# A change to a kernel

A Trainium2 kernel in raw Bass. Each change is traced through the code before it is run; then its result is given, and at the end why.

## The inputs

From the reference program:

~~~python
D_MODEL = 1024
BATCH = 1
SEQ = 512
DEPTH = 2
N_EVEN = (DEPTH + 1) // 2
N_ODD = DEPTH // 2
D_FF = 2816
RMS_EPS = 1e-6
ROPE_THETA = 10000.0
GLA_HEADS = 4
GLA_DK = 64
GLA_DV = 128
GLA_GATE_RANK = 16
GLA_GATE_TAU = 16.0
GLA_CHUNK = 64
POOL_WINDOWS = (2, 4, 8, 16)
POOL_GROUPS = 4
POOL_GROUP_DIM = 128
POOL_DIM = POOL_GROUPS * POOL_GROUP_DIM
ATT_HEADS = 8
ATT_KV_HEADS = 2
ATT_HEAD_DIM = 128
IDX_HEADS = 4
IDX_DIM = 64
TOPK_MAX = 256
Q_BLOCK = 128
EVEN_SIZES = (GLA_HEADS * GLA_DK, GLA_HEADS * GLA_DK, GLA_HEADS * GLA_DV, GLA_HEADS * GLA_DV, GLA_GATE_RANK, POOL_DIM)
EVEN_IN = sum(EVEN_SIZES)
EVEN_SPLITS = tuple(int(s) for s in np.cumsum(EVEN_SIZES)[:-1])
EVEN_MIX = GLA_HEADS * GLA_DV + POOL_DIM
ODD_SIZES = (ATT_HEADS * ATT_HEAD_DIM, ATT_KV_HEADS * ATT_HEAD_DIM, ATT_KV_HEADS * ATT_HEAD_DIM, IDX_HEADS * IDX_DIM, IDX_DIM, IDX_HEADS)
ODD_IN = sum(ODD_SIZES)
ODD_SPLITS = tuple(int(s) for s in np.cumsum(ODD_SIZES)[:-1])
CHUNK = 64
def setup_inputs(seed=0):
    out = dict(first_inputs(seed))
    for name, value in second_inputs(seed + 1).items():
        if name != "x":
            out[name + "_2"] = value
    return out
def setup_inputs(seed=0):
    import zlib
    import numpy as np
    out = dict(_drawn_inputs(seed))
    spreads = {}
    factors = {'ffn1_norm': 3.213,
     'ffn2_norm': 4.175,
     'gla_out_norm': 14.901,
     'pool_scale': 10.645,
     'final_norm': 2.782,
     'ada_b_2': 3.18,
     'a_norm_w_2': 3.113,
     'b_qn_w_2': 8.0,
     'b_kn_w_2': 8.0}
    for name, (base, spread) in spreads.items():
        noise = np.random.default_rng([zlib.crc32(name.encode()), seed]).standard_normal(out[name].shape)
        drawn = base * np.exp(spread * noise) if base else spread * noise
        out[name] = __import__('jax').numpy.asarray(drawn.astype(out[name].dtype))
    for name, factor in factors.items():
        out[name] = (out[name] * factor).astype(out[name].dtype)
    return out
~~~

## The kernel

This version passes the check below. Parts that the changes do not touch are left out, as marked.

~~~python
from contextlib import ExitStack
import concourse.bass as bass
from concourse import mybir
ALU = mybir.AluOpType
ACT = mybir.ActivationFunctionType
AX = mybir.AxisListType
F32 = mybir.dt.float32
F32R = mybir.dt.float32r
I32 = mybir.dt.int32
P = 128
T = 512
D = 1024
KT = D // P
TT = T // P
# ... lines 15 to 24 left out
GLA_CH = T // GLA_CHUNK
# ... lines 26 to 28 left out
GDN_QK, GDN_HEADS, GDN_DH, CONV = 8, 16, 128, 4
GDN_QW, GDN_VW = GDN_QK * GDN_DH, GDN_HEADS * GDN_DH
# ... lines 31 to 34 left out
RAW, SPLIT, BANKS = 4, 4, 4
# ... lines 36 to 43 left out
GDN_B_ALL, GDN_T_ALL = 1 + (6 + 2) * GDN_QK, 1 + (6 + KT) * GDN_QK
# ... lines 45 to 66 left out
class Steps:
    def __init__(self, sem, names, lead=0):
        self.sem, self.names, self.n, self.lead = sem, list(names), len(names), lead
        self.at = {name: k + 1 + lead for k, name in enumerate(self.names)}
        assert len(self.at) == self.n
        self.next = 0
    def done(self, name):
        assert self.names[self.next % self.n] == name, (name, self.names[self.next % self.n])
        self.next += 1
        return self.sem, 1
    def after(self, name, turn=0):
        return self.sem, turn * self.n + self.at[name]
    def turns_before(self, turn):
        return self.sem, turn * self.n + self.lead
# ... lines 81 to 84 left out
def first_and_second_block(nc, a, out):
    with ExitStack() as ctx:
        def sem(name):
            return ctx.enter_context(nc.semaphore(name))
# ... lines 89 to 108 left out
        sq = [tile(f"sq{k}", 46 + k) for k in range(2)]
# ... lines 110 to 150 left out
        block_done = sem("block_done")
# ... lines 152 to 200 left out
        def split_hi(act, b, i=0, n=0, raws=None):
            raw = raw_of(b)
            act.wait_ge(*loaded(raw, i, n if raws is None else raws))
# ... lines 204 to 209 left out
        def products(pe, b, out, rhs_hi, rhs_lo, kts, first, last, i=0, n=0, part=None, parts=2, raws=None, low=None, half=None):
            if not part:
                pe.wait_ge(w_lo_done, RAW + raw_of(b) + 1 + i * (n if raws is None else raws))
            s = b % SPLIT
            for kk, kt in enumerate(kts):
                if part is not None and kk // (KT // parts) != part:
                    continue
                w = slice(kk * P, kk * P + P)
                for m, (lhs, rhs) in enumerate(((w_hi[s], rhs_hi), (w_hi[s], rhs_lo), (w_lo[s], rhs_hi))):
                    if low is not None and m == 1:
# ... lines 220 to 222 left out
            if part is None or part == parts - 1:
                mm.then_inc(block_done, 1)
            elif half is not None:
# ... lines 226 to 246 left out
        def project_pe(pe, run, b0, t0, count, r=None, begun=0):
# ... lines 248 to 256 left out
            for u in range(begun, min(count, 4)):
                if u == begun and r is not None:
# ... lines 259 to 295 left out
        def down_act(act, b0, kts, after, begun=0):
# ... lines 297 to 313 left out
        def down_dve(dve, b0, t0, kts, scale, after=None, begun=0):
# ... lines 315 to 333 left out
        def square_of(r, k):
            return sq_w[0] if r == 7 and k == KT - 3 else sq[k % 2] if k else sumsq
# ... lines 336 to 355 left out
        def sums_pool(pool, r):
            for k in range(1, sums_of(r) + 1):
# ... lines 358 to 360 left out
                pool.tensor_tensor(sumsq[:], sumsq[:], sq[k % 2][:], ALU.add).then_inc(sum_added, 1)
# ... lines 362 to 373 left out
        def rest_pe(pe, r):
            pe.wait_ge(squared, KT * (r + 1))
            for t in range(TT):
                mm = pe.matmul(bank[4][:, t:t + 1], sq[1][:, t * P:t * P + P], ones[:, 0:1], start=False, stop=True, skip_group_check=True)
# ... lines 378 to 434 left out
            def after(k):
                fold_hi(act, gain, k, ready, count0)
                square_act(act, r, k, ready, count0)
            return after
        def fold_dve(dve, gain, run, ready, count0):
            def after(k):
                dve.wait_ge(ready, count0 + k)
                dve.wait_ge(x_hi_done, KT * run + k + 1)
                x = slice(k * T, k * T + T)
                dve.scalar_tensor_tensor(x_lo[:, x], hres[:, x], gain[:, k:k + 1], x_hi[:, x].bitcast(F32),
                                         ALU.mult, ALU.subtract).then_inc(x_ready, 1)
# ... lines 446 to 495 left out
        def ffn_sp(sp, f, wi, wo, behind=None):
            b0, _ = BASE[f"ffn{f}"]
            def own(o, i=0, n=0, raws=0):
                src = weight_cols(wi, bass.ds(i * (n // 2 * P) + o // 2 * P + o % 2 * FF, P))
                load_raw(sp, raw_of(b0 + o), src, i, raws)
            for o in range(AHEAD):
                own(o)
# ... lines 503 to 505 left out
            if turns:
                m = ADA_FFNS.index(f)
                with sp.Fori(0, turns) as i:
                    for u in range(4):
                        own(AHEAD + u, i, 4, 8)
                        load_raw(sp, raw_of(b0 + AHEAD + u) + 1, weight_cols(a["ada_w_2"][m], bass.ds(i * (4 * P) + u * P, P)), i, 8)
            o0 = AHEAD + 4 * turns
            if f in SEVEN:
                for o in range(AHEAD, 2 * SEVEN_AT):
                    own(o)
# ... lines 516 to 519 left out
            with sp.Fori(0, (2 * FT - o0) // 4) as i:
                for u in range(4):
                    own(o0 + u, i, 4, 4)
            for o in range(o0 + (2 * FT - o0) // 4 * 4, 2 * FT):
                own(o)
# ... lines 525 to 578 left out
        def ffn_pe(pe, f, run, r, begun=0):
# ... lines 580 to 597 left out
            elif not ada_of(f):
                project_pe(pe, run, b0, t0, 2 * FT, r, begun)
            else:
                def one(o, i=0, turns=0, raws=4, column=None, part=None):
                    if column is not None:
# ... lines 603 to 658 left out
        def ffn_dve(dve, f, r, after, first=None, gain=None):
# ... lines 660 to 663 left out
            def turn(o0, raws, turn0, i, ada, taken=None):
                for s in range(2):
# ... lines 666 to 677 left out
                    if taken is not None:
                        ada_take(dve, f, s, taken, i)
# ... lines 680 to 696 left out
            elif ada_of(f):
# ... lines 698 to 1130 left out
        class Gla:
# ... lines 1132 to 1144 left out
            e_mid, e_end, e_all, end = ([gla_cols[:, (2 * k + m) * GLA_CH:(2 * k + m + 1) * GLA_CH] for m in range(2)] for k in range(4))
# ... lines 1146 to 1152 left out
            dve = Steps(sem("gla_dve"), [f"{n}{m}" for m in range(2) for n in ("la", "cum", "rel", "end")]
# ... lines 1154 to 1180 left out
        def gla_pe(pe, run, r):
# ... lines 1182 to 1228 left out
            def squares_summed(h):
                pe.wait_ge(*G.act.after(f"sq{h}"))
                pe.wait_ge(*G.dve.after(f"pw{5 - h}" if h >= 2 else f"add1{(6, 5)[h]}"))
                pe.matmul(bank[6 + h % 2][:], ones[:], G.o_sq[h % 2][:], start=True, stop=True).then_inc(*s.done(f"sum{h}"))
            def pooled(g):
                pe.wait_ge(*G.act.after(f"ln{3 - g}" if g >= 2 else f"oc{3 - g}"))
# ... lines 1235 to 1324 left out
        def gla_act(act, r, after):
# ... lines 1326 to 1343 left out
            for m in range(2):
# ... lines 1345 to 1350 left out
                act.wait_ge(*G.dve.after(f"end{m}"))
                act.activation(G.e_end[m], G.end[m], ACT.Exp, scale=tau).then_inc(*s.done(f"e_end{m}"))
# ... lines 1353 to 1370 left out
            def squares(*heads):
                for h in heads:
# ... lines 1373 to 1375 left out
                    act.activation(G.o_sq[h % 2][:], bank[4 + h % 2][:], ACT.Square).then_inc(*s.done(f"sq{h}"))
                for h in heads:
                    act.activation(G.o_n[h][:], bank[4 + h % 2][:], ACT.Copy, scale=par[:, R_GLAN + h:R_GLAN + h + 1]).then_inc(*s.done(f"oc{h}"))
            def logarithms(*heads):
                for h in heads:
                    act.wait_ge(*G.pe.after(f"sum{h}"))
                    act.activation(G.o_rs[h][:], bank[6 + h % 2][:], ACT.Ln, bias=eps_c, scale=1.0 / P).then_inc(*s.done(f"ln{h}"))
# ... lines 1383 to 1394 left out
            for h in range(4):
                act.wait_ge(*s.after(f"ln{h}"))
# ... lines 1397 to 1409 left out
        def gla_dve(dve, r, after):
            G, s = Gla, Gla.dve
            def taken(n):
                u = GLA_BLOCKS.index(n)
                split_lo(dve, G.b0 + u + AHEAD)
                dve.wait_ge(block_done, SPLIT + G.b0 + u + 1)
                out = G.a_lr if n == "a" else {"q": G.q, "k": G.k, "v": G.v, "g": G.g, "u": G.u}[n[0]][int(n[1])]
                dve.tensor_tensor(out[:], gla_bank(n)[:], rstd[:], ALU.mult).then_inc(tile_free, 1)
            folded_dve(dve, r)
            for n in ("a", "k0", "k1", "q0"):
                taken(n)
            for m in range(2):
# ... lines 1422 to 1430 left out
                dve.tensor_tensor(G.end[m], b[:, :, 63], b[:, :, 31], ALU.subtract).then_inc(*s.done(f"end{m}"))
            taken("q1")
# ... lines 1433 to 1437 left out
            for n in ("v0", "v1", "v2", "v3"):
                taken(n)
# ... lines 1440 to 1470 left out
            taken("u3")
# ... lines 1472 to 1474 left out
            taken("u2")
            masked(1)
            taken("u1")
# ... lines 1478 to 1480 left out
            taken("u0")
# ... lines 1482 to 1492 left out
            taken("g0")
            taken("g1")
            pooled(3)
            pooled(2)
            taken("g2")
# ... lines 1498 to 1500 left out
            taken("g3")
# ... lines 1502 to 1550 left out
        class Dsa:
# ... lines 1552 to 1571 left out
            pe = Steps(sem("dsa_pe"), ["sw_kk", "sw_qi0", "sw_qi1", "wt"] + [f"is{t}{h}" for t in range(1, TT) for h in range(IDX_HEADS)]
# ... lines 1573 to 1626 left out
        def dsa_pe(pe, run, r):
# ... lines 1628 to 1643 left out
            def index(t):
                for h in range(IDX_HEADS):
# ... lines 1646 to 1648 left out
                    pe.matmul(bank[4 + h][:], S.qi[h // 2][x, t * P:t * P + P], S.kk[x, :], start=True, stop=True).then_inc(*s.done(f"is{t}{h}"))
# ... lines 1650 to 1728 left out
        def dsa_act(act, r, after):
# ... lines 1730 to 1742 left out
            def relus(t):
                for h in range(IDX_HEADS):
                    act.wait_ge(*S.pe.after(f"is{t}{h}"))
# ... lines 1746 to 1799 left out
        def dsa_dve(dve, r, after):
# ... lines 1801 to 1812 left out
            def taken(u, dst):
                split_lo(dve, S.b0 + u + AHEAD)
                dve.wait_ge(block_done, SPLIT + S.b0 + u + 1)
                dve.tensor_tensor(dst[:], bank[(S.t0 + u) % BANKS][:], rstd[:], ALU.mult).then_inc(tile_free, 1)
# ... lines 1817 to 1832 left out
            first, own, upper = bank[S.t0 % BANKS], slice(0, 64), slice(64, P)
            dve.tensor_tensor(S.kk[own, :], first[own, :], rstd[own, :], ALU.mult)
            dve.tensor_tensor(S.kk[upper, :], first[own, :], rstd[own, :], ALU.mult)
            dve.tensor_tensor(S.wi[0:4, :], first[64:68, :], rstd[64:68, :], ALU.mult).then_inc(tile_free, 1)
            for u, dst in ((1, S.qi[0]), (2, S.qi[1])):
                taken(u, dst)
# ... lines 1839 to 1955 left out
        class Gdn:
# ... lines 1957 to 1959 left out
            sq, dn_off = ([tile(f"gdn_{n}{h}", k + h) for h in range(2)] for n, k in (("sq", 10), ("dn_off", 12)))
# ... lines 1961 to 1965 left out
            zs = [tile(f"gdn_zs{h}", 18 + h) for h in range(2)]
            v_tok, kdec, qdec, attnT, E, Pw, W1, W2, W3, W5 = (
                [tile(f"gdn_{n}{h}", 23 + 10 * h + k) for h in range(2)]
                for k, n in enumerate(("v_tok", "kdec", "qdec", "attnT", "E", "P", "W1_", "W2_", "W3_", "W5_")))
            T = tile("gdn_T", 43, 2)[:, :].rearrange("p (c x) -> p c x", x=P)
            XT, X, F, m, V1, F2, V, CY = Pw[0], Pw[1], W2[0], W2[1], W3[1], W5[0], W5[1], W3[0]
# ... lines 1972 to 1974 left out
            reset, last_row = W5[0], W1[1]
            rows_saved, gb_loaded, out_done, halves_begun = (sem(f"gdn_{n}") for n in ("rows_saved", "gb_loaded", "out_done", "halves_begun"))
            prep_pe = Steps(sem("gdn_prep_pe"), ["turn", "last"])
            prep_act = Steps(sem("gdn_prep_act"), ["beta", "x", "ax", "ex", "ln", "ea", "eg", "egl", "kd"])
            prep_dve = Steps(sem("gdn_prep_dve"), ["pick", "sp", "g", "cum", "last_row", "beta", "gt", "neg_eg", "negb", "diff"])
            prep_pool = Steps(sem("gdn_prep_pool"), ["gates", "ones", "reset", "zero"])
        class GdnAt:
            def __init__(self, kind, m=0):
                self.kind, self.m = kind, m
                names = {"front": "q k v0 v1", "first": "q k v0 v1 z0 z1", "mid": "q k v0 v1 Oa Ob z0 z1", "last": "z0 z1 Oa Ob", "end": "Oa Ob"}[kind].split()
                self.b = Gdn.b0 + {"front": 1, "first": 5, "mid": 11 + 8 * m, "last": 59, "end": 63}[kind]
                self.t = Gdn.t0 + {"front": 1, "first": 5, "mid": 11 + 14 * m, "last": 95, "end": 105}[kind]
                self.block = {n: self.b + k for k, n in enumerate(names)}
                outs = [x for n in names for x in ([f"O{q}" for q in range(KT)] if n == "Oa" else [] if n == "Ob" else [n])]
                self.tile = {n: self.t + k for k, n in enumerate(outs)}
            def bank(self, n):
                return bank[self.tile[n] % BANKS]
            def free(self, n, i):
                return tile_free, self.tile[n] + 1 + i * 28
            def taken(self, n, i):
                return tile_free, BANKS + self.tile[n] + 1 + i * 28
            def through(self, n, i):
                return block_done, SPLIT + self.block[n] + 1 + i * 16
        GDN_BESIDE = {
            "first": {"kt": "k0", "kk": "k1", "vt": "k2", "sel": "k3", "inv": "v00 v01 v02 v03 v10 v11", "c": "v12", "v": "v13", "y": "z00",
                      "at": "z01", "vn0": "z02", "ks1": "z03", "vn1": "z10", "ks2": "z11", "vn2": "z12", "vn3": "z13"},
            "mid": {"kt": "q0", "kk": "q1", "vt": "q2", "sel": "q3", "inv": "k0 k1 k2 k3 v00 v01 v02", "c": "v03", "f2": "v10", "v": "v11 v12", "y": "v13 O0",
                    "at": "O1", "vn0": "O2", "ds0": "O3", "ks1": "O4", "vn1": "O5", "ds1": "O6", "ks2": "O7", "vn2": "z00", "ds2": "z01",
                    "ks3": "z02", "vn3": "z03 z10", "o3": "z11 z12 z13"},
            "last": {"kt": "z00", "kk": "z01", "inv": "z02 z03 z10 z11 z12 z13", "v": "O0", "y": "O1", "at": "O2", "vn0": "O3", "ks1": "O4",
                     "vn1": "O5", "vn2": "O6", "sums": "O7"}}
        GDN_SPLITS = {"first": {"vc": "k", "f": "v0", "f2": "v1", "vn0": "z0", "end": "z1"},
                      "mid": {"start": "q", "vc": "k", "f": "v0", "f2": "v1", "vn0": "Oa", "vn3": "Ob", "end": "z0 z1"},
                      "last": {"start": "z0", "f": "z1", "f2": "Oa"}}
        GDN_LOWS = {"first": {"vc": "k", "f": "v0", "f2": "v1", "vn0": "z0", "end": "z1"},
                    "mid": {"PT": "q", "vc": "k", "f": "v0", "f2": "v1", "at": "Oa", "vn3": "Ob", "end": "z0 z1"},
                    "last": {"PT": "z0", "f": "z1", "f2": "Oa"}}
        GDN_STEPS = INV_BLOCK - 1
        GDN_EARLY = ("q", "k", "v0")
        class GdnNext:
            pe = Steps(sem("gdn_next_pe"), ["sums"])
            act = Steps(sem("gdn_next_act"), ["cw0", "cw1", "cs0", "cw2", "cs1", "sq_q", "sq_k", "cw3", "ss",
                                              "ln", "rs_k", "half_q", "rs_q", "dec_0", "dec_1", "eg_0", "eg_1"])
            act_v = Steps(sem("gdn_next_act_v"), ["cs2", "cs3"])
            dve = Steps(sem("gdn_next_dve"), [f"c{n}{u}" for u in range(4) for n in "ab"])
            pool = Steps(sem("gdn_next_pool"), both(["da", "db"]) + ["n_k", "n_q"] + both(["dn", "in", "off"]))
        class GdnOut:
# ... lines 2022 to 2028 stand in the diff
                       + ["f", "g", "c", "f2", "v", "y", "at"]
                       + [n for t in range(TT) for n in (both([f"ks{t}"]) if t else []) + both([f"vn{t}"])
                          + [f"{n}{t}_{h}" for h in range(2) for n in (["o", "ds"] if t < TT - 1 else ["o"])]]
                       + ["sums"])
            act = Steps(sem("gdn_act"), ["kc", "vc_0", "vc_1", "fa", "fb", "c", "f2a", "y", "bt", "ct"]
                        + [n for t in range(TT) for n in both([f"vn{t}"])] + both(["sq", "oc"]))
            dve = Steps(sem("gdn_dve"), both(["m", "in", "E", "at"]) + [f"{n}{k}" for k in range(GDN_STEPS) for n in ("ta", "tb")]
                        + ["P", "PT", "ga", "gb", "ha", "hb", "f2b", "va", "vb", "at"]
                        + [n for t in range(TT) for n in (both([f"r{t}"]) if t else []) + (both([f"s{t}"]) if t < TT - 1 else [])])
            pool = Steps(sem("gdn_pool"), both(["qd"]) + ["eye"] + both(["kd"]))
        def gdn_turns(eng, body):
            body(0, None, 0, GdnAt("first"))
            for i in range(GDN_QK // 2 - 1):
                for m in range(2):
                    body(i * 2 + (1 + m), i * 2 + m, i, GdnAt("mid", m))
            body(GDN_QK - 1, GDN_QK - 2, 0, GdnAt("last"))
        def gdn_gate(at, i, h):
            t = at.t - 2 + h
            return (block_done, SPLIT + at.b - 1 + h + i * 16), bank[t % BANKS], (tile_free, BANKS + t + i * 28), (tile_free, BANKS + t + 1 + i * 28)
        def gdn_odd(at):
            return {"first": 0, "mid": 1 - at.m, "last": 1}[at.kind]
        def first(h):
            return bank[(4, 7)[h]]
        def second(h):
            return bank[(5, 6)[h]]
        def t3(x):
            return x[:, :].rearrange("p (t c) -> p t c", c=P)
        def by_row(x):
            return x[:, :].rearrange("p (t c) -> p t c", t=1).to_broadcast([P, TT, P])
        def by_col(x, h):
            return x[:, bass.ds(h * TT, TT)].rearrange("p (t c) -> p t c", c=1).to_broadcast([P, TT, P])
        def gdn_sp(sp):
            G, w, wo, b0 = Gdn, a["a_w_in_2"][0], a["a_w_out_2"][0], Gdn.b0
# ... lines 2062 to 2065 left out
            def of_out(at, p, i):
                for h, n in enumerate(("Oa", "Ob")):
# ... lines 2068 to 2075 left out
            at = GdnAt("front")
            for n in ("q", "k", "v0", "v1"):
                of_pair(at, n, 0, 0)
            first = GdnAt("first")
# ... lines 2080 to 2085 left out
            def turn(j, p, i, at):
                for n in at.block:
                    if p is None and n in GDN_EARLY:
                        pass
                    elif n in ("q", "k", "v0", "v1"):
                        of_pair(at, n, j + 1, i)
                    elif n == "Oa":
                        of_out(at, p, i)
                    elif n != "Ob":
# ... lines 2095 to 2099 left out
            of_out(GdnAt("end"), GDN_QK - 1, 0)
        def gdn_pe(pe, run):
# ... lines 2102 to 2116 left out
            def of_E(r, cols):
                return lambda c: G.E[c // TT][r, (c % TT) * P + cols.start:(c % TT) * P + cols.stop]
# ... lines 2119 to 2127 left out
            def out_tile(at, i, p, q):
                pe.wait_ge(*at.free(f"O{q}", i))
                if q == 0:
                    pe.wait_ge(*GdnOut.dve.after("lo_1", p))
                out = at.bank(f"O{q}")
                for h, n in enumerate(("Oa", "Ob")):
# ... lines 2134 to 2144 left out
            def sums_next(j):
                for u, n in ((0, "q"), (1, "k")):
                    pe.wait_ge(*N.act.after(f"sq_{n}", j))
                    mm = pe.matmul(second(0)[64 * u:64 * u + 64], ones[:, 0:64], G.sq[u][:], start=True, stop=True)
# ... lines 2149 to 2151 left out
            at = GdnAt("front")
# ... lines 2153 to 2166 left out
            for part in range(4):
                project(GdnAt("first"), 0, "q", part)
            def turn(j, p, i, at):
                act, dve, pool = ((lambda n, S=S: pe.wait_ge(*S.after(n, j))) for S in (H.act, H.dve, H.pool))
                kT = G.kT[gdn_odd(at)]
                def beside(step):
                    for unit in GDN_BESIDE[at.kind].get(step, "").split():
                        if unit[0] == "O":
# ... lines 2175 to 2178 left out
                if p is not None:
# ... lines 2180 to 2182 left out
                if p is not None:
                    pe.wait_ge(*GdnOut.act.after("ln", p))
                else:
                    pe.wait_ge(*N.act.after("ss", j))
                if p is None:
# ... lines 2188 to 2190 left out
                if p is None:
# ... lines 2192 to 2266 left out
            at = GdnAt("end")
            def share(q, h, begins):
                b, out, x = at.block[("Oa", "Ob")[h]], at.bank(f"O{q}"), slice(q * P, q * P + P)
                if begins:
                    pe.wait_ge(*at.free(f"O{q}", 0))
                if q == 0:
                    pe.wait_ge(w_lo_done, RAW + raw_of(b) + 1)
                    pe.wait_ge(*GdnEnd.act.after(f"hi_{h}"))
# ... lines 2275 to 2277 left out
                if q == 0:
                    pe.wait_ge(*GdnEnd.dve.after(f"lo_{h}"))
# ... lines 2280 to 2282 left out
                elif not begins:
# ... lines 2284 to 2291 left out
        def gdn_tap(tap, u, j):
            row = R_CONV + 32 * tap
            return bass.ds((j + row) if u == 0 else (j + (row + GDN_QK)) if u == 1 else (j * 2 + (row + 2 * GDN_QK + u - 2)), 1)
# ... lines 2295 to 2297 left out
        def gdn_act(act, after):
# ... lines 2299 to 2310 left out
            act.activation(G.ax[r, :], G.ex[r, :], ACT.Ln, bias=1.0).then_inc(*s.done("ln"))
# ... lines 2312 to 2314 left out
            def conv(u, j, i, at, odd):
                act.wait_ge(*at.through(GDN_CONV[u], i))
                act.activation(gdn_conv(u, odd)[:], at.bank(GDN_CONV[u])[:], ACT.Copy, scale=par[:, gdn_tap(3, u, j)]).then_inc(*N.act.done(f"cw{u}"))
            def silu(u, i, at, odd):
                x = gdn_conv(u, odd)
                act.wait_ge(*at.taken(GDN_CONV[u], i))
                act.activation(x[:], x[:], ACT.Silu).then_inc(*(N.act if u < 2 else N.act_v).done(f"cs{u}"))
            def squares(j, odd, p=None):
                if p is not None:
                    act.wait_ge(*GdnOut.dve.after("lo_1", p))
                for u in range(2):
                    act.wait_ge(*N.act.after(f"cs{u}", j))
                    act.activation(G.sq[u][:], gdn_conv(u, odd)[:], ACT.Square).then_inc(*N.act.done(f"sq_{'qk'[u]}"))
            def sums(j):
                act.wait_ge(*N.pe.after("sums", j))
                act.activation(G.sq[1][:], second(0)[:], ACT.Copy).then_inc(*N.act.done("ss"))
            def roots(j):
                act.wait_ge(*N.act.after("ss", j))
                act.activation(G.sq[0][:], G.sq[1][:], ACT.Ln, bias=eps_qk, scale=scale_qk).then_inc(*N.act.done("ln"))
                a, b = slice(0, 64), slice(64, P)
                act.wait_ge(*N.act.after("ln", j))
                act.activation(G.sq[1][a, :], G.sq[0][b, :], ACT.Exp, scale=-0.5)
                act.activation(G.sq[1][b, :], G.sq[0][b, :], ACT.Exp, scale=-0.5).then_inc(*N.act.done("rs_k"))
                act.wait_ge(*N.act.after("rs_k", j))
                act.activation(G.sq[0][b, :], G.sq[0][a, :], ACT.Exp, scale=-0.5).then_inc(*N.act.done("half_q"))
                act.wait_ge(*N.act.after("half_q", j))
                act.activation(G.sq[0][a, :], G.sq[0][a, :], ACT.Exp, scale=-0.5).then_inc(*N.act.done("rs_q"))
# ... lines 2342 to 2347 left out
                    act.wait_ge(*N.pool.after(f"db_{h}", j))
                    act.activation(G.dec[h][:], G.dec[h][:], ACT.Exp).then_inc(*N.act.done(f"dec_{h}"))
            front = GdnAt("front")
            split(front, 0, "q")
            conv(0, 0, 0, front, 0)
            split(front, 0, "k")
            conv(1, 0, 0, front, 0)
            act.wait_ge(*G.prep_dve.after("gt"))
            act.activation(G.eg, G.g, ACT.Exp).then_inc(*s.done("eg"))
            silu(0, 0, front, 0)
            split(front, 0, "v0")
            conv(2, 0, 0, front, 0)
            silu(1, 0, front, 0)
            squares(0, 0)
            conv(3, 0, 0, front, 0)
            act.preload_act_table_set("natural_log_exp_and_others")
            sums(0)
            roots(0)
            decays(0)
            act.wait_ge(*G.prep_pe.after("last"))
            act.activation(G.egl, first(0)[:, 0:64], ACT.Exp).then_inc(*s.done("egl"))
            split(front, 0, "v1")
            split(GdnAt("first"), 0, "q")
            gate_rows(0)
            act.wait_ge(*G.prep_dve.after("diff"))
            act.activation(G.kd, G.diff, ACT.Exp).then_inc(*s.done("kd"))
            for u in (2, 3):
                silu(u, 0, front, 0)
            def spread_roots(p, O):
                a, b, own = slice(0, 64), slice(64, P), (0 if O is GdnEnd else p)
                act.wait_ge(*H.pe.after("sums", p))
                act.activation(G.W5[0][:], first(0)[:], ACT.Ln, bias=eps_c, scale=1.0 / P).then_inc(*O.act.done("ln"))
                act.wait_ge(*O.act.after("ln", own))
                act.activation(G.W5[1][a, :], G.W5[0][b, :], ACT.Exp, scale=-0.5)
# ... lines 2382 to 2392 stand in the diff
                act.activation(G.zs[h][:], src[:], ACT.Silu).then_inc(tile_free, 1)
            def high(p):
                for h in range(2):
                    act.wait_ge(*GdnOut.dve.after(f"o_{h}", p))
                    act.activation(G.o_hi[h][:], G.sq[h][:], ACT.Copy).then_inc(*GdnOut.act.done(f"hi_{h}"))
            def turn(j, p, i, at):
                pe, dve, pool, own = ((lambda n, S=S: act.wait_ge(*S.after(n, j))) for S in (H.pe, H.dve, H.pool, H.act))
                odd, more = 1 - gdn_odd(at), at.kind != "last"
                def run(step, out, src, f, **kw):
                    act.activation(out, src, f, **kw).then_inc(*H.act.done(step))
                def splits(point):
                    for n in GDN_SPLITS[at.kind].get(point, "").split():
                        split(at, i, n)
                def halves(x):
                    return x.rearrange("p (c x) -> p c x", x=INV_PART)
                if p is not None:
                    inverse_roots(p)
                pe("kt")
                run("kc", G.k_tok[:], second(0)[:], ACT.Copy)
                splits("start")
                for h in range(2):
                    pe(f"vt_{h}")
                    run(f"vc_{h}", G.v_tok[h][:], second(1 - h)[:], ACT.Copy)
                splits("vc")
                if p is not None:
                    for h in range(2):
                        gate(h, *gdn_gate(at, i, h)[:3])
                if more:
                    pool("qd_1")
                    conv(0, j + 1, i, at, odd)
                    conv(1, j + 1, i, at, odd)
                a, b = slice(0, P // 2), slice(P // 2, P)
                pe("f")
                run("fa", G.F[a, :], first(0)[a], ACT.Copy)
# ... lines 2427 to 2435 left out
                if p is not None:
# ... lines 2437 to 2445 left out
                else:
                    for h in range(2):
                        gate(h, at.through(f"z{h}", i), at.bank(f"z{h}"), (tile_free, BANKS + at.tile[f"z{h}"]))
                pe("at")
                run("ct", G.T[a, :, b], halves(first(1)[a]), ACT.Copy)
                if more:
                    sums(j + 1)
                for t in range(TT):
                    if not more and t == TT - 1:
                        act.preload_act_table_set("natural_log_exp_and_others")
                    for h in range(2):
                        pe(f"vn{t}_{h}")
                        if t >= 2:
                            pe(f"o{t - 2}_{h}")
                            pe(f"ds{t - 2}_{h}")
                        run(f"vn{t}_{h}", G.W1[h][:, (1 + t % 2) * P:(2 + t % 2) * P], first(h)[:, (t % 2) * P:(t % 2) * P + P], ACT.Copy,
                            scale=G.beta[:, bass.ds((j * 2 + h) * TT + t, 1)])
                    splits(f"vn{t}")
                    if more and t == 0:
                        for u in (2, 3):
                            silu(u, i, at, odd)
                    if more and t == 1:
                        act.preload_act_table_set("natural_log_exp_and_others")
                        roots(j + 1)
                        decays(j + 1)
                    if more and t == 2:
                        gate_rows(j + 1)
                for h in range(2):
                    pe(f"o{TT - 1}_{h}")
                    run(f"sq_{h}", G.W3[h][:], second(h)[:], ACT.Square)
                for h in range(2):
                    if more:
                        act.wait_ge(*N.pool.after("n_q", j + 1))
                    run(f"oc_{h}", G.sq[h][:], second(h)[:], ACT.Copy, scale=par[:, R_GDNN:R_GDNN + 1])
                splits("end")
            gdn_turns(act, turn)
# ... lines 2482 to 2490 stand in the diff
                after(q)
            split(end, 0, "Ob")
        def gdn_dve(dve):
            G, N, H, s = Gdn, GdnNext, GdnTurn, Gdn.prep_dve
            project_dve(dve, G.b0, G.t0, 1, lambda k, src: dve.tensor_copy(G.raw[:], src))
            for g in range(4):
                one = [P, 4, P // INV_BLOCK, INV_BLOCK]
                made = dve.tensor_copy(G.pick[g][:, :].rearrange("p (k b c) -> p k b c", k=4, c=INV_BLOCK),
                                       ident[:, :].rearrange("p (b k c) -> p k b c", k=INV_BLOCK, c=1)[:, 4 * g:4 * g + 4].to_broadcast(one))
            made.then_inc(*s.done("pick"))
            r = slice(32, 48)
            dve.wait_ge(*G.prep_act.after("ea"))
            dve.scalar_tensor_tensor(G.x[r, :], G.x[r, :], 0.0, G.ax[r, :], ALU.max, ALU.add).then_inc(*s.done("sp"))
            dve.wait_ge(*s.after("sp"))
            dve.tensor_scalar(G.x[r, :], G.x[r, :], neg_a[r, :], -1.0, ALU.mult, ALU.mult).then_inc(*s.done("g"))
            dve.wait_ge(*s.after("g"))
            dve.wait_ge(*G.prep_pool.after("reset"))
            dve.tensor_tensor_scan(G.gates[r, :], G.reset[r, :], G.x[r, :], 0.0, ALU.mult, ALU.add).then_inc(*s.done("cum"))
# ... lines 2509 to 2514 stand in the diff
                c, src = gdn_conv(u, odd), at.bank(GDN_CONV[u])
                for d, n in ((1, "a"), (2, "b"), (3, None)):
                    if d > 1:
                        dve.wait_ge(*N.dve.after(f"c{'ab'[d - 2]}{u}", j))
                    ins = dve.scalar_tensor_tensor(c[:, d:T], src[:, 0:T - d], par[:, gdn_tap(3 - d, u, j)], c[:, d:T], ALU.mult, ALU.add)
                    if n:
                        ins.then_inc(*N.dve.done(f"c{n}{u}"))
                    else:
                        ins.then_inc(tile_free, 1)
            def out_tile(at, i, p, q):
                dve.wait_ge(*(at.through("Ob", i) if q == KT - 1 else (G.out_done, p * (KT - 1) + (q + 1))))
                h = hres[:, q * T:q * T + T]
                dve.scalar_tensor_tensor(h, at.bank(f"O{q}")[:], mod[:, 2 * KT + q:2 * KT + q + 1], h, ALU.mult, ALU.add).then_inc(tile_free, 1)
            front = GdnAt("front")
            split(front, 0, "q")
            dve.wait_ge(*G.prep_pe.after("turn"))
            for n, dst, c in (("beta", G.beta, 0), ("gt", G.g, 32)):
                dve.tensor_copy(dst.rearrange("p (h t) -> p t h", t=TT),
                                bank[6][:, 0:48 * TT].rearrange("p (t x) -> p t x", x=48)[:, :, c:c + 16]).then_inc(*s.done(n))
            conv(0, 0, 0, front, 0)
            dve.wait_ge(*G.prep_act.after("eg"))
            dve.tensor_scalar(G.neg_eg, G.eg, -1.0, None, ALU.mult).then_inc(*s.done("neg_eg"))
            dve.wait_ge(*s.after("beta"))
            dve.tensor_scalar(G.negb, G.beta, -1.0, None, ALU.mult).then_inc(*s.done("negb"))
            split(front, 0, "k")
            conv(1, 0, 0, front, 0)
            split(front, 0, "v0")
            for u in (2, 3):
                conv(u, 0, 0, front, 0)
            final_norm_dve(dve)
            dve.wait_ge(*G.prep_act.after("egl"))
            dve.tensor_tensor(G.diff, first(0)[:, 0:64], G.g, ALU.subtract).then_inc(*s.done("diff"))
            split(front, 0, "v1")
            split(GdnAt("first"), 0, "q")
            def normed(p):
                for h in (1, 0):
                    dve.wait_ge(*GdnOut.act.after(f"rs_{h}", p))
                    dve.wait_ge(*H.act.after(f"oc_{h}", p))
                    dve.tensor_tensor(G.sq[h][:], G.sq[h][:], G.W5[h][:], ALU.mult).then_inc(*GdnOut.dve.done(f"on_{h}"))
            def gated(p, gates):
                for h in range(2):
                    dve.wait_ge(*GdnOut.dve.after(f"on_{h}", p))
                    dve.wait_ge(*gates[h])
                    dve.tensor_tensor(G.sq[h][:], G.sq[h][:], G.zs[h][:], ALU.mult).then_inc(*GdnOut.dve.done(f"o_{h}"))
            def low(p):
                for h in range(2):
                    dve.wait_ge(*GdnOut.act.after(f"hi_{h}", p))
                    dve.tensor_tensor(G.o_lo[h][:], G.sq[h][:], G.o_hi[h][:].bitcast(F32), ALU.subtract).then_inc(*GdnOut.dve.done(f"lo_{h}"))
            def turn(j, p, i, at):
                pe, act, pool, own = ((lambda n, S=S: dve.wait_ge(*S.after(n, j))) for S in (H.pe, H.act, H.pool, H.dve))
                odd, more = 1 - gdn_odd(at), at.kind != "last"
                def done(step):
                    return H.dve.done(step)
# ... lines 2568 to 2572 left out
                def outs(*qs):
                    if p is not None:
                        for q in qs:
                            out_tile(at, i, p, q)
                if p is not None:
# ... lines 2578 to 2582 left out
                for h in range(2):
                    own(f"m_{h}")
                    dve.tensor_reduce(G.C[:, TT * h:TT * h + TT, :], G.W1[h][:, :].rearrange("p (t b i) -> p t i b", t=TT, i=INV_BLOCK), AX.X,
                                      ALU.add).then_inc(*done(f"in_{h}"))
                for h in range(2):
                    dve.wait_ge(*N.pool.after(f"off_{h}", j))
                    tt(f"E_{h}", G.E[h][:], first(0)[:], G.dn_off[h][:], ALU.mult)
# ... lines 2590 to 2593 left out
                for k in range(GDN_STEPS):
# ... lines 2595 to 2598 left out
                    if k:
                        own(f"tb{k - 1}")
# ... lines 2601 to 2603 left out
                    own(f"ta{k}")
                    tt(f"tb{k}", G.inv[:, :, k + 1:INV_BLOCK], G.inv[:, :, k + 1:INV_BLOCK], G.tmp[:, :, 0:n], ALU.add)
                own(f"tb{GDN_STEPS - 1}")
# ... lines 2607 to 2609 left out
                own("P")
# ... lines 2611 to 2616 left out
                if more:
                    if p is not None:
                        dve.wait_ge(*gdn_gate(at, i, 1)[3])
                    conv(0, j + 1, i, at, odd)
                if p is not None:
                    gated(p, [gdn_gate(at, i, h)[3] for h in range(2)])
                pe("g")
                for n, r, src in (("ga", a, second(0)), ("gb", b, second(1))):
                    dve.tensor_copy(G.m[r, :], src[r]).then_inc(*done(n))
                for n, r, src in (("ha", a, second(0)), ("hb", b, second(1))):
                    tt(n, halves(G.V1[r, :]), halves(src[r]), eye(r), ALU.add)
                pe("f2")
                dve.tensor_copy(G.F2[b, :], first(1)[b]).then_inc(*done("f2b"))
                splits("vc")
                if p is not None:
                    low(p)
                pe("v")
                own("hb")
                for n, r, src in (("va", a, second(0)), ("vb", b, second(1))):
                    tt(n, G.V[r, :], G.V1[r, :], src[r], ALU.add)
                splits("f")
                if more:
                    conv(1, j + 1, i, at, odd)
                    conv(2, j + 1, i, at, odd)
                pe("at")
                dve.tensor_copy(G.T[a, :, a], halves(first(0)[a])).then_inc(*done("at"))
                if more:
                    conv(3, j + 1, i, at, odd)
                splits("f2")
                if not more and p is not None:
                    dve.wait_ge(tile_free, BANKS + at.tile["O0"])
                    outs(0, 1)
                splits("at")
                for t in range(TT):
                    if t:
                        for h in range(2):
                            pe(f"ks{t}_{h}")
                            x = slice(t * P, t * P + P)
                            dve.scalar_tensor_tensor(G.W1[h][:, 3 * P:4 * P], first(h)[:, 3 * P:4 * P], G.neg_eg[:, bass.ds((j * 2 + h) * TT + t, 1)],
# ... lines 2656 to 2663 stand in the diff
                        pe(f"ds{t}_{h}")
                        S, add = G.W1[h][:, 0:P], first(h)[:, 2 * P:3 * P]
                        if t:
                            own(f"s{t - 1}_{h}")
                            dve.scalar_tensor_tensor(S, S, G.egl[:, bass.ds((j * 2 + h) * TT + t, 1)], add, ALU.mult, ALU.add).then_inc(*done(f"s{t}_{h}"))
                        else:
                            dve.tensor_copy(S, add).then_inc(*done(f"s{t}_{h}"))
                    if more:
                        outs(*((1,), (3, 4), (6,), ())[t])
                    else:
                        outs(*((), (4,), (6,), ())[t])
# ... lines 2675 to 2692 stand in the diff
            split(last, 0, "Ob")
            split(end, 0, "Oa")
            for q in range(KT):
                out_tile(end, 0, p, q)
            split(end, 0, "Ob")
        def gdn_pool(pool):
            G, N, H, s = Gdn, GdnNext, GdnTurn, Gdn.prep_pool
            pool.wait_ge(x_ready, KT * 7)
            pool.memset(G.gates[:], 0.0).then_inc(*s.done("gates"))
            pool.memset(G.reset[:], 1.0).then_inc(*s.done("ones"))
            pool.wait_ge(*s.after("ones"))
            pool.memset(t3(G.reset)[:, :, 0:1], 0.0).then_inc(*s.done("reset"))
            pool.wait_ge(*s.after("reset"))
            pool.memset(G.T[P // 2:P, :, 0:P // 2], 0.0).then_inc(*s.done("zero"))
            def front(j, odd):
                pool.wait_ge(G.gb_loaded, j * 32 + 32)
                for h in range(2):
                    pool.tensor_tensor(t3(G.dec[h]), t3(G.gb[h]), by_row(not_above), ALU.add).then_inc(*N.pool.done(f"da_{h}"))
                for h in range(2):
                    pool.wait_ge(*N.pool.after(f"da_{h}", j))
                    pool.tensor_tensor(t3(G.dec[h]), t3(G.dec[h]), by_col(G.g, j * 2 + h), ALU.subtract).then_inc(*N.pool.done(f"db_{h}"))
                for u, n in ((1, "k"), (0, "q")):
                    x = gdn_conv(u, odd)
                    pool.wait_ge(*N.act.after(f"rs_{n}", j))
                    pool.tensor_tensor(x[:], x[:], G.sq[u][:], ALU.mult).then_inc(*N.pool.done(f"n_{n}"))
                for h in range(2):
                    pool.wait_ge(*N.act.after(f"dec_{h}", j))
                    pool.tensor_tensor(t3(G.dn_off[h]), t3(G.dec[h]), by_col(G.negb, j * 2 + h), ALU.mult).then_inc(*N.pool.done(f"dn_{h}"))
                for n, dst, mask in (("in", G.dn_in, in_block), ("off", G.dn_off, off_block)):
                    for h in range(2):
                        pool.wait_ge(*N.pool.after(f"dn_{h}" if n == "in" else f"in_{h}", j))
                        pool.tensor_tensor(t3(dst[h]), t3(G.dn_off[h]), by_row(mask), ALU.mult).then_inc(*N.pool.done(f"{n}_{h}"))
            pool.wait_ge(*G.prep_dve.after("negb"))
            front(0, 0)
            def turn(j, p, i, at):
# ... lines 2728 to 2730 left out
                if p is not None:
# ... lines 2732 to 2743 left out
                if at.kind != "last":
                    dve("PT" if p is None else "vb")
                    front(j + 1, 1 - gdn_odd(at))
            gdn_turns(pool, turn)
        class Fox:
# ... lines 2749 to 2754 left out
            sq, sd = ([tile(f"fox_{n}{k}", t + k) for k in range(2)] for n, t in (("sq", 31), ("sd", 33)))
            p_all, pT = [tile(f"fox_p{h}", 36 + 3 * h, 3) for h in range(2)], [tile(f"fox_pT{k}", t) for k, t in enumerate((42, 43, 47, 35, 44))]
            gated = tile("fox_gated", 46)
            act = Steps(sem("fox_act"), ["x", "ax", "ex", "ln", "high", "own_high"])
# ... lines 2759 to 2766 left out
        class FoxTurn:
            units = range(2 * TT)
            pe = Steps(sem("fox_turn_pe"), [f"s{u}" for u in units] + [f"t{u}" for u in units] + ["v"])
            act = Steps(sem("fox_turn_act"), [f"ex{u}" for u in units] + [n for u in units for n in [f"pc{u}"] + ["zs"] * (u == 5)] + ["hi"], 2 * 8 + 2)
# ... lines 2771 to 2807 left out
        def fox_next_pe(pe, n, j, m, i):
# ... lines 2809 to 2813 left out
            if n in (7, 11):
                k = (7, 11).index(n)
                pe.wait_ge(*N.act.after(f"sq_{'qk'[k]}", j))
                pe.matmul(fox_bank(m, k)[:], ones64[:], F.sq[k][:], start=True, stop=True).then_inc(*N.pe.done(f"sum_{'qk'[k]}"))
# ... lines 2818 to 2822 left out
        def fox_next_act(act, n, j, m, i, scored):
# ... lines 2824 to 2826 left out
            if n in (5, 9):
                k = (5, 9).index(n)
                act.wait_ge(*fox_taken(m, k, i))
                act.activation(F.sq[k][:], (F.q, F.k)[k][:], ACT.Square).then_inc(*N.act.done(f"sq_{'qk'[k]}"))
            if n in (8, 11):
# ... lines 2832 to 2835 left out
                act.activation(F.sd[k][:], F.sd[k][:], ACT.Exp, scale=-0.5).then_inc(*N.act.done(f"rs_{'qk'[k]}"))
# ... lines 2837 to 2854 left out
        def fox_next_dve(dve, n, j, m, i, scored):
# ... lines 2856 to 2859 left out
            def normed(k, x, row):
                n = "qk"[k]
                dve.wait_ge(*N.act.after(f"rs_{n}", j))
# ... lines 2863 to 2964 left out
        def fox_act(act, after):
# ... lines 2966 to 2969 left out
            def forget():
# ... lines 2971 to 2977 left out
                act.activation(F.ax[r, :], F.ex[r, :], ACT.Ln, bias=1.0).then_inc(*s.done("ln"))
# ... lines 2979 to 2988 left out
            def turn(j, i, m, last):
                act.preload_act_table_set("natural_log_exp_and_others")
                for n in range(16):
# ... lines 2992 to 2997 left out
                    else:
# ... lines 2999 to 3006 left out
                        if u == 5:
                            act.wait_ge(*fox_taken(m, 3, i))
                            act.activation(F.z[m][:], F.z[m][:], ACT.Silu).then_inc(*H.act.done("zs"))
# ... lines 3010 to 3013 left out
        def fox_dve(dve, after):
# ... lines 3015 to 3018 left out
            for n in range(16):
                fox_next_dve(dve, n, 0, 0, 0, None)
                if n == 8:
                    dve.wait_ge(*F.act.after("ln"))
# ... lines 3023 to 3038 left out
            def turn(j, i, m, last):
# ... lines 3040 to 3042 left out
                def gate():
                    dve.wait_ge(*H.pe.after("v", j))
                    dve.wait_ge(*H.act.after("zs", j))
# ... lines 3046 to 3256 left out
            def after(k):
                if k == KT - 1:
                    act.activation(small[:, 72 + r % 8:73 + r % 8], eps_c, ACT.Sqrt)
                act.wait_ge(tile_free, resid("fox") + k)
                x = slice(k * T, k * T + T)
                if k == KT - 1:
                    square_act(act, r, k, tile_free, resid("fox"))
                act.activation(y_T[:, x], hres[:, x], ACT.Copy, scale=gain[:, k:k + 1]).then_inc(out_normed, 1)
                if k < KT - 1:
                    square_act(act, r, k, tile_free, resid("fox"))
# ... lines 3267 to 3407 left out
~~~

## The check

Each version is built for the chip and then run in the instruction-level simulator with its race detector on. The run must end, and the outputs must be finite and agree with the reference within bounds. A version can fail by a data race, a semaphore race, a deadlock, NaN or inf, wrong values, a read of memory that it has not written, or a refusal by the build. The simulator fills memory that was never written with NaN and refuses most reads of bytes that still belong to an earlier tile.

## Change 1, to the kernel above

~~~diff
--- before.py
+++ after.py
@@ -2022,7 +2022,7 @@
             act = Steps(sem("gdn_out_act"), ["ln", "rs_1", "half_0", "rs_0"] + both(["hi"]))
             dve = Steps(sem("gdn_out_dve"), ["on_1", "on_0"] + both(["o", "lo"]))
         class GdnEnd:
-            act = Steps(sem("gdn_end_act"), ["ln", "rs_1", "half_0", "rs_0", "hi_1", "hi_0"])
+            act = Steps(sem("gdn_end_act"), ["ln", "rs_1", "half_0", "hi_1", "rs_0", "hi_0"])
             dve = Steps(sem("gdn_end_dve"), ["z_0", "z_1", "o_1", "o_0", "lo_1", "lo_0"])
         class GdnTurn:
             pe = Steps(sem("gdn_pe"), ["kt", "kk", "qk", "vt_0", "vt_1"] + [f"sel{g}" for g in range(4)]
@@ -2382,11 +2382,14 @@
                 act.activation(G.W5[1][b, :], G.W5[0][b, :], ACT.Exp, scale=-0.5).then_inc(*O.act.done("rs_1"))
                 act.wait_ge(*O.act.after("rs_1", own))
                 act.activation(G.W5[0][b, :], G.W5[0][a, :], ACT.Exp, scale=-0.5).then_inc(*O.act.done("half_0"))
+            def first_root(p, O):
+                a, own = slice(0, 64), (0 if O is GdnEnd else p)
                 act.wait_ge(*O.act.after("half_0", own))
                 act.activation(G.W5[0][a, :], G.W5[0][a, :], ACT.Exp, scale=-0.5).then_inc(*O.act.done("rs_0"))
             def inverse_roots(p):
                 O = GdnOut
                 spread_roots(p, O)
+                first_root(p, O)
             def gate(h, through, src, before):
                 act.wait_ge(*through)
                 act.wait_ge(*before)
@@ -2482,9 +2485,13 @@
             end = GdnAt("end")
             E = GdnEnd
             spread_roots(GDN_QK - 1, E)
-            for h in (1, 0):
+            def end_hi(h):
                 act.wait_ge(*E.dve.after(f"o_{h}"))
                 act.activation(G.o_hi[h][:], G.sq[h][:], ACT.Copy).then_inc(*E.act.done(f"hi_{h}"))
+            act.wait_ge(*GdnAt("last").through("Ob", 0))
+            end_hi(1)
+            first_root(GDN_QK - 1, E)
+            end_hi(0)
             split(GdnAt("last"), 0, "Ob")
             split(end, 0, "Oa")
             for q in range(KT):
@@ -2509,6 +2516,19 @@
             dve.tensor_copy(G.last_row[:, 0:P], ident[:, P - 1:P].to_broadcast([P, P])).then_inc(*s.done("last_row"))
             def split(at, i, n):
                 split_lo(dve, at.block[n] + AHEAD, i, 16)
+            p = GDN_QK - 1
+            end = GdnAt("end")
+            last = GdnAt("last")
+            E = GdnEnd
+            def scaled_gates():
+                for h in range(2):
+                    dve.wait_ge(*H.act.after(f"oc_{h}", p))
+                    dve.wait_ge(*last.taken(f"z{h}", 0))
+                    dve.tensor_tensor(G.sq[h][:], G.sq[h][:], G.zs[h][:], ALU.mult).then_inc(*E.dve.done(f"z_{h}"))
+            def scaled_share(h):
+                dve.wait_ge(*E.act.after(f"rs_{h}"))
+                dve.wait_ge(*E.dve.after(f"z_{h}"))
+                dve.tensor_tensor(G.sq[h][:], G.sq[h][:], G.W5[h][:], ALU.mult).then_inc(*E.dve.done(f"o_{h}"))
             def conv(u, j, i, at, odd):
                 dve.wait_ge(*at.through(GDN_CONV[u], i))
                 dve.wait_ge(*N.act.after(f"cw{u}", j))
@@ -2656,8 +2676,12 @@
                                                      G.v_tok[h][:, x], ALU.mult, ALU.add).then_inc(*done(f"r{t}_{h}"))
                     if more:
                         outs(*((0,), (2,), (5,), (7,))[t])
+                    elif t < TT - 1:
+                        outs(*((2,), (3,), (5,))[t])
                     else:
-                        outs(*((2,), (3,), (5,), (7,))[t])
+                        scaled_gates()
+                        scaled_share(1)
+                        outs(7)
                     for h in range(2):
                         if t == TT - 1:
                             continue
@@ -2675,18 +2699,7 @@
                     splits(f"vn{t}")
                 splits("end")
             gdn_turns(dve, turn)
-            p = GDN_QK - 1
-            end = GdnAt("end")
-            last = GdnAt("last")
-            E = GdnEnd
-            for h in range(2):
-                dve.wait_ge(*H.act.after(f"oc_{h}", p))
-                dve.wait_ge(*last.taken(f"z{h}", 0))
-                dve.tensor_tensor(G.sq[h][:], G.sq[h][:], G.zs[h][:], ALU.mult).then_inc(*E.dve.done(f"z_{h}"))
-            for h in (1, 0):
-                dve.wait_ge(*E.act.after(f"rs_{h}"))
-                dve.wait_ge(*E.dve.after(f"z_{h}"))
-                dve.tensor_tensor(G.sq[h][:], G.sq[h][:], G.W5[h][:], ALU.mult).then_inc(*E.dve.done(f"o_{h}"))
+            scaled_share(0)
             for h in (1, 0):
                 dve.wait_ge(*E.act.after(f"hi_{h}"))
                 dve.tensor_tensor(G.o_lo[h][:], G.sq[h][:], G.o_hi[h][:].bitcast(F32), ALU.subtract).then_inc(*E.dve.done(f"lo_{h}"))
~~~

### Trace

1. The diff in order.
 - `GdnEnd.act` names become `ln, rs_1, half_0, hi_1, rs_0, hi_0`.
 - On ScalarE, `spread_roots` ends at `half_0`. The write of `W5[0][a]` moves to `first_root`, and `inverse_roots` calls both.
 - The ScalarE tail adds a wait on `GdnAt("last").through("Ob", 0)`, then runs `end_hi(1)`, `first_root`, `end_hi(0)`.
 - VectorE gains `scaled_gates` and `scaled_share` (`G.sq`, `G.zs`, `G.W5`), plus `p`, `end`, `last`, `E` defined earlier.
 - In the last turn at t = 3, `outs(7)` moves behind `scaled_gates()` and `scaled_share(1)`.
 - The VectorE tail keeps only `scaled_share(0)` before the low parts.

2. Does `Steps.done` see its names in order? ScalarE issues ln 1, rs_1 2, half_0 3, hi_1 4, rs_0 5, hi_0 6, which matches the new list. For `GdnOut` the sequence stays ln, rs_1, half_0, rs_0. VectorE issues z_0, z_1 and o_1 inside the last turn, then o_0, lo_1, lo_0. The list is `"z_0", "z_1", "o_1", "o_0", "lo_1", "lo_0"`, so every assertion holds.

3. Are names and turn numbers right inside the closures? `turn(j, p, i, at)` has its own p = 6 in the last turn, while `scaled_gates` binds the outer `p = GDN_QK - 1` = 7. It therefore waits for `oc_h` of turn 7. `outs(7)` still uses the turn's p = 6, which is right because the last turn's output tiles belong to pair 6. In `first_root`, `own` is 0 for `GdnEnd` and p otherwise, the same rule as in `spread_roots`; it defines its own `a`. The `else` branch sits in the t loop outside the h loop and is reached only for not `more`, t = 3, so it runs once.

4. Can VectorE stall at `oc_h` with something needed still behind it? `r3_0` and `r3_1` are issued before the branch, and `s2_h` was issued at t = 2. ScalarE needs `vn3`, then `o3_h`, then writes `sq_h` and `oc_h`. At t = 3 the h loop over `ds` does nothing. The only moved VectorE instruction is `outs(7)`, whose effect is `tile_free` for O7. In the last turn O0 is tile 97 and O7 is 104. `free("O7")` is 105, which equals `taken("O3")` = 4 + 100 + 1, and O3 is taken at t = 1. PE can produce O7 without any later VectorE action, whether it stands before or after the `sums` matmul.

5. Could O7 lack its weights? Block 62 is `Ob` of the last turn. A split names `at.block[n] + AHEAD`, so block 62 was split from an earlier block; the latest possible one is block 61, at point `f2`, on both engines. That precedes t = 3. The splits after the tail cover later blocks and keep their place behind `end_hi(0)` and the low parts.

6. Does the chain of the two engines close into a cycle? VectorE `o_1` needs `rs_1`, which needs PE `sums`, which needs the squares of turn 7. ScalarE then waits for block_done ≥ 4 + 62 + 1 = 67, posted by PE at O7. `hi_1` needs `o_1`, already issued ahead of `outs(7)`. `rs_0` follows `hi_1`. VectorE does `outs(7)` after the same block, then `o_0` after `rs_0`, then the low parts. `hi_0` needs only `o_0`. Each arrow points backwards, so there is no cycle. Tile O0 of the end (105) needs O4 taken, done at t = 1; its O3 (108) needs O7 taken, and VectorE's `outs(7)` depends only on block 62 and `o_1`.

7. Does `hi_1` overwrite `G.o_hi[1]` while PE still reads pair 6's values? Formerly `o_1` followed VectorE's `outs(7)`, which waited for the whole of Ob. With `o_1` now ahead of that, this cover is gone from the `o_1` semaphore. The inserted line `act.wait_ge(*GdnAt("last").through("Ob", 0))` restores it: 67 is posted by the last product of O7. The Trainium skill's TensorE page says that matmuls start and complete in program order, so all readers of both `o_hi` tiles are finished. It also covers `hi_0`.

8. And `G.o_lo`? `lo_1` is issued by VectorE after its own `out_tile` for q = 7, whose wait is again `through("Ob", i)`. PE's readers are finished by then.

9. Is `G.sq` or `G.zs` touched too soon? `z_h` waits for `oc_h` of turn 7, the writer of `G.sq[h]`. For `G.zs`, `taken("z0")` = 100 and `taken("z1")` = 101. VectorE already waited for `BANKS + at.tile["O0"]` = 101 before `outs(0, 1)`, so both gates had landed. `o_1` waits for `z_1`, which supplies the same-engine semaphore that the Trainium skill's VectorE page asks for in a read after write. `low(6)`, which reads the old `G.sq`, stands far earlier and its relation to `oc_h` is unchanged.

10. Does anything disturb `G.W5`? `o_1` reads `W5[1]`, complete at rs_1. Meanwhile `half_0` and `first_root` write `W5[0]` only. `first_root` waits for `half_0`, which had read `W5[0][a]`. `o_0` reads `W5[0]` after `rs_0`, now 5, which includes `half_0` at 3. `hi_1` between them touches `o_hi[1]` and `sq[1]` only, behind `o_1`.

11. Do the renumbered semaphore values remain unambiguous? `GdnEnd.act` is incremented by ScalarE alone. PE's `GdnEnd.act.after("hi_1")` becomes 4 and follows the name. `block_done` is incremented by PE alone. `tile_free` for O7 is still posted by VectorE after O6 and before the end tiles, with all ScalarE gates earlier, so the order of its increments is kept.

12. Does PSUM gain an overlap? The moved products work in SBUF. `outs(7)` reads bank 104 % 4 = 0 after block 62 completed; the next user of bank 0 is end tile O3, held by `free` until O7 is taken. ScalarE's `ln` reads bank 4 behind `sums`, as before. All operands are F32 tiles already legal for these operations.

13. Weighing: the riskiest new access is `hi_1` into `G.o_hi[1]`, since moving `o_1` ahead of `outs(7)` removed its cover; the added wait for 67 closes it. The possible stall at t = 3 closes through `taken("O3")` = `free("O7")` = 105. The left-out body of PE's `sums` step is unchanged and either order of O7 and sums works. The forecast is a pass.

Verdict before the run: it passes the check (chance of passing: 90 in 100).

### Result

The version passed the check. It also gave the right result on a Trainium2 chip.

## Why change 1 passed

A near version failed with a data race:

~~~text
RaceCondition: Single-core race (core 0)
WRITE(gdn_o_hi1_203) without proper synchronization with prior op READ(gdn_o_hi1_203) which is PE instruction #11490, but this WRITE is only synchronized with PE instructions through #11484.
Prior Instruction I-22390 :  PE Matmult out=[dt.float32@bank0_set:[[512, 128], [1, 512]]] in=[dt.float32r@gdn_o_hi1_203_set:[[512, 128], [1, 512]], dt.float32r@w_lo2_62_set+896:[[1024, 128], [1, 128]]] start_tensor_calc=False stop_tensor_calc=True tile_size=(128, 128) tile_position=(0, 0)  update:S[block_done]++1
[cut]
~~~

From that version to this one:

~~~diff
--- before.py
+++ after.py
@@ -2489,4 +2489,5 @@
                 act.wait_ge(*E.dve.after(f"o_{h}"))
                 act.activation(G.o_hi[h][:], G.sq[h][:], ACT.Copy).then_inc(*E.act.done(f"hi_{h}"))
+            act.wait_ge(*GdnAt("last").through("Ob", 0))
             end_hi(1)
             first_root(GDN_QK - 1, E)
~~~

The riskiest access is the write of `G.o_hi[1]` by `end_hi(1)`. PE still multiplies pair 6's high part out of that tile for O7 while ScalarE prepares the last pair.

Before the change, `o_1` was issued on VectorE after `outs(7)`, whose `out_tile` waits on `at.through("Ob", i)`. The wait for `o_1` therefore also told ScalarE that block 62 was finished. The change puts `scaled_share(1)` ahead of `outs(7)`, so `o_1` no longer carries that.

The added `act.wait_ge(*GdnAt("last").through("Ob", 0))` supplies it directly. Its threshold is 4 + 62 + 1 = 67, counted from `Gdn.b0`, whose value is not printed, and it is posted by the last product of O7. The Trainium skill's TensorE page says that matmuls complete in program order, so every earlier reader is finished too, and `end_hi(0)` comes later on the same engine.

The near version lacks exactly this line. Its message names a WRITE of `gdn_o_hi1` against PE #11490, which reads that tile with `w_lo2_62`, writes `bank0` and updates `block_done`, while the write is ordered only through #11484. The offset 896 = 7 * 128 in `w_lo2_62` picks the columns of O7. Tile 104 % 4 = 0 and block 62 % 4 = 2 fit as well, if the unprinted bases `Gdn.t0` and `Gdn.b0` are multiples of 4.

The rule, that an overwrite needs an ordering after the last read, comes from the message. The low parts stay safe because VectorE's own `outs(7)` precedes them.

The trace in hindsight. The forecast was right. Step 7 decided it: it named the cover lost by moving `o_1` and the wait for 67 that restores it, and the near version's message confirms both. Step 4 is false where it says "The only moved VectorE instruction is `outs(7)`": both `z_h` multiplies and `o_1` moved too, from the tail into the last turn at t = 3. Steps 6 and 9 handle those, so the outcome stands. Step 5 needs only that the unprinted `AHEAD` is at least 1, and steps 4 and 13 allow either place of PE's left-out `sums`; the pass settles that neither causes a stall in this version. The trace gives its block and tile numbers as if `Gdn.b0` and `Gdn.t0` were 0, which the printed code does not show; the comparisons hold for any base, but the bank number in step 12 needs `Gdn.t0` to be a multiple of 4. Counted from those bases the values are correct: 97 and 104 for O0 and O7, 105 for `free("O7")`, 100 and 101 for the gates. The 4 for `hi_1` needs no base.

To carry over. When an instruction is moved ahead of one that waited on another engine, list every later wait on the moved instruction's semaphore and check whether it also stood for that other engine's last read of a buffer about to be overwritten.
